# A change to a kernel

A Trainium2 kernel in raw Bass. Each change is traced through the code before it is run; then its result is given, and at the end why.

## The inputs

From the reference program:

~~~python
D_MODEL = 1024
BATCH = 1
SEQ = 1024
DEPTH = 2
GRID_W = 64
EPS = 1e-6
A_HEADS = 8
A_HEAD_DIM = D_MODEL // 16
A_WIDTH = A_HEADS * A_HEAD_DIM
CONV_WIDTH = 3
B_GROUPS = 4
B_GROUP_DIM = D_MODEL // 8
B_WIDTH = B_GROUPS * B_GROUP_DIM
EVEN_IN = 4 * A_WIDTH + 2 * B_WIDTH
EVEN_MIX = A_WIDTH + B_WIDTH
HEAD_DIM = 128
N_HEADS = D_MODEL // HEAD_DIM
N_KV_HEADS = N_HEADS // 4
Q_WIDTH = N_HEADS * HEAD_DIM
KV_WIDTH = N_KV_HEADS * HEAD_DIM
ODD_IN = 2 * Q_WIDTH + 2 * KV_WIDTH
ROPE_THETA = 10000.0
Q_BLOCK = 128
N_EVEN = (DEPTH + 1) // 2
N_ODD = DEPTH // 2
DEPTH_2 = 1
D_MIX = 2 * D_MODEL
D_POOL = D_MIX // 2
D_MLSTM = D_MIX - D_POOL
POOL_WINDOWS = (2, 4, 8, 16)
N_POOL_GROUPS = len(POOL_WINDOWS)
POOL_GROUP_DIM = D_POOL // N_POOL_GROUPS
N_HEADS_2 = 4
HEAD_DIM_2 = D_MLSTM // N_HEADS_2
QKV_BLOCK = 4
N_QKV_BLOCKS = D_MLSTM // QKV_BLOCK
CONV_WIDTH_2 = 5
CHUNK = 128
N_DIRS = 2
NEG_INF = -1e30
_drawn_inputs = setup_inputs
def setup_inputs(seed=0):
    out = dict(first_inputs(seed))
    for name, value in second_inputs(seed + 1).items():
        if name != "x":
            out[name + "_2"] = value
    return out
def setup_inputs(seed=0):
    import zlib
    import numpy as np
    out = dict(_drawn_inputs(seed))
    spreads = {}
    factors = {'norm_odd': 8.0, 'q_gain': 8.0, 'k_gain': 8.0, 'conv_b_2': 4.996}
    for name, (base, spread) in spreads.items():
        noise = np.random.default_rng([zlib.crc32(name.encode()), seed]).standard_normal(out[name].shape)
        drawn = base * np.exp(spread * noise) if base else spread * noise
        out[name] = __import__('jax').numpy.asarray(drawn.astype(out[name].dtype))
    for name, factor in factors.items():
        out[name] = (out[name] * factor).astype(out[name].dtype)
    return out
~~~

## The kernel

This version passes the check below. Parts that the changes do not touch are left out, as marked.

~~~python
from contextlib import ExitStack
import numpy as np
import concourse.bass as bass
from concourse import mybir
P = 128
S = 1024
D = 1024
KT = D // P
HALF = 512
EPS = 1e-6
F32 = mybir.dt.float32
F32R = mybir.dt.float32r
# ... lines 13 to 17 left out
HEADS, KV_HEADS = 8, 2
# ... lines 19 to 22 left out
PAD = 8
MH = 4
MD = 256
VE = MD + 1
CH = S // P
NDIR = 2
# ... lines 29 to 31 left out
BASE = np.cumsum([0, EVEN_IN, EVEN_OUT, ODD_IN, ODD_OUT, SEC_IN, SEC_OUT]).tolist()
# ... lines 33 to 41 left out
def linker(eng, step):
    count = {}
    def link(instruction, semaphore=None):
        semaphore = step if semaphore is None else semaphore
        instruction.then_inc(semaphore, 1)
        count[id(semaphore)] = count.get(id(semaphore), 0) + 1
        eng.wait_ge(semaphore, count[id(semaphore)])
    def signal(semaphore):
        eng.sem_inc(semaphore, 1)
        count[id(semaphore)] = count.get(id(semaphore), 0) + 1
    return link, signal
def build(nc, x_t, weight_units, channel_params, ident_in, dft_d, dft_s, rope, edge, masks, block_mask,
          qkv_blocks, gate_w, gate_b, pool_w, reset_mask, out):
    ctx = ExitStack()
    with ctx:
        def sem(name):
            return ctx.enter_context(nc.semaphore(name))
# ... lines 59 to 81 left out
        ones = keep("ones", [P, P])
# ... lines 83 to 94 left out
        phase_start = at[0]
# ... lines 96 to 114 left out
        q_hi = keep("q_hi", [P, 2, S], F32R)
        q_lo = keep("q_lo", [P, 2, S], F32R)
# ... lines 117 to 124 left out
        sz_q = keep("sz_q", [P, 2, S])
        q_raw = keep("q_raw", [P, 2, S])
        sq_b = keep("sq_b", [P, S])
        rstd_b = keep("rstd_b", [P, S])
# ... lines 129 to 148 left out
        pw_sb = keep("pw_sb", [P, 2, 2, MD])
# ... lines 150 to 159 left out
        k_tok = keep("k_tok", [P, 2, CH, MD])
        bm_b = keep("bm_b", [P, NDIR, S])
# ... lines 162 to 168 stand in the diff
        blocks_e = keep("blocks_e", [P, 3, KT, 4])
        bmask_e = keep("bmask_e", [P, 32])
        mask_sb = keep("mask_sb", [P, NDIR, P])
        g_tok = keep("g_tok", [P, CH, 32])
        decay_b = keep("decay_b", [P, 2 * MH, CH])
        small = keep("small", [P, NDIR, 4])
# ... lines 175 to 195 left out
        out_e = keep("out_e", [P, 2, S])
        mz_sb = keep("mz_sb", [P, 2, S])
        at[0] = op_start
        o_hi = keep("o_hi", [P, 2 * KT, S], F32R)
        assert at[0] == phase_start
        xf = keep("xf", [P, KT, S])
        o_lo = keep("o_lo", [P, 2 * KT, S], F32R)
# ... lines 203 to 205 left out
        pair = [ctx.enter_context(nc.psum_tensor(f"pair{i}", [P, S], F32)) for i in range(2)]
        aux = ctx.enter_context(nc.psum_tensor("aux", [P, 4 * HALF], F32))
# ... lines 208 to 214 left out
        pair_free = [sem(f"pair_free{i}") for i in range(2)]
# ... lines 216 to 222 left out
        y_made = sem("y_made")
# ... lines 224 to 228 left out
        qsq, qstat, qrstd, qr_ready = sem("qsq"), sem("qstat"), sem("qrstd"), sem("qr_ready")
        raw_ready = sem("raw_ready")
        qhi_ready, q_ready = sem("qhi_ready"), sem("q_ready")
        bg_done, bg_free = sem("bg_done"), sem("bg_free")
# ... lines 233 to 249 left out
        bm_loaded, bm_ready = sem("bm_loaded"), sem("bm_ready")
        prep_done, prep_act, ones_made = sem("prep_done"), sem("prep_act"), sem("ones_made")
# ... lines 252 to 257 stand in the diff
        JOBS = BASE[5] + KT
        def job_of(unit):
# ... lines 260 to 264 left out
        OP0 = {"even": 0, "y1": KT, "odd": 2 * KT, "y2": 3 * KT, "in": 4 * KT, "y3": 5 * KT}
        UNIT0 = {"even": BASE[0], "y1": BASE[1], "odd": BASE[2], "y2": BASE[3], "in": BASE[4], "y3": BASE[5]}
        Y0 = {"y1": 0, "y2": KT, "y3": 2 * KT}
        Y_DRAM = {"y1": y1_dram, "y2": y2_dram, "y3": y3_dram}
        THROUGH = {"y1": KT - 2, "y2": KT - 1, "y3": 2 * KT - 2}
        STORED = {"y1": (0, 0), "y2": (3, 3), "y3": (7, 6)}
        def stored(layer, n):
            return 16 * (STORED[layer][n % 2] + n // 2 + 1)
        def back(layer, k):
# ... lines 274 to 279 stand in the diff
        @block.sync
        def _(sp):
# ... lines 282 to 288 left out
            def store_y(layer, n, buf):
                if n < THROUGH[layer]:
                    sp.wait_ge(y_made, Y0[layer] + n + 1)
                    sp.dma_start(Y_DRAM[layer][n], buf[:, n % 2, :]).then_inc(y_stored[n % 2], 16)
            def load_y(layer, k, buf, slots):
                sp.wait_ge(y_stored[k % 2], stored(layer, k))
                if k >= slots:
                    sp.wait_ge(op_ready, OP0[layer] + k - slots + 1)
# ... lines 297 to 306 left out
            for j in range(AB):
# ... lines 308 to 310 left out
                if j == 2:
                    sp.wait_ge(op_ready, KT)
                    for k in range(THROUGH["y1"]):
# ... lines 314 to 318 left out
            sp.wait_ge(op_ready, OP0["odd"] + KT)
            sp.wait_ge(x_stored, 16 * KT)
            sp.dma_start(rope_sb[:, :, :], rope).then_inc(rope_in, 16)
            for h in range(HEADS):
# ... lines 323 to 329 stand in the diff
                    for k in range(KT):
                        sp.dma_start(xc[:, k, :], x1_dram[k]).then_inc(x_loaded[k], 16)
            weights_to(BASE[3] + 4)
            sp.wait_ge(op_ready, OP0["y2"] + KT)
# ... lines 334 to 355 left out
            sp.wait_ge(y_made, Y0["y3"] + KT)
# ... lines 357 to 388 left out
            def load_bm(h):
                if h >= 1:
                    sp.wait_ge(wt_made, NDIR * h)
# ... lines 392 to 394 left out
            def load_mz(h):
                for t in range(2):
                    if h >= 1:
                        sp.wait_ge(y_made, Y0["y3"] + KT + 2 * h + t - 1)
# ... lines 399 to 405 left out
            for h in range(MH):
                if h + 1 < MH:
                    load_bm(h + 1)
                else:
                    sp.wait_ge(prep_done, 8 * MH)
                    sp.wait_ge(y_made, Y0["y3"] + KT + 2 * (MH - 2))
# ... lines 412 to 424 left out
            for k in range(KT):
                sp.wait_ge(op_ready, OP0["y3"] + max(q for q in range(THROUGH["y3"]) if q % KT == k) + 1)
                sp.dma_start(xf[:, k, :], x2_dram[k]).then_inc(x_loaded[k], 16)
            sp.wait_ge(op_ready, OP0["y3"] + 2 * KT)
# ... lines 429 to 431 left out
            for k in range(KT):
                sp.wait_ge(out_made, k + 1)
                sp.dma_start(out[k], xf[:, k, :]).then_inc(out_stored[k % 2], 16)
# ... lines 435 to 437 left out
        def _(pool):
# ... lines 439 to 450 left out
            for h in range(MH):
                pool.wait_ge(bm_loaded, 32 * (h + 1))
                for d in range(NDIR):
                    rows = bm_b[:, d, :].rearrange("p (c s) -> p c s", c=CH)
                    pool.tensor_tensor(rows, rows, mask_sb[:, d, :].unsqueeze(1).broadcast_to([P, CH, P]),
                                       ALU.add).then_inc(bm_ready, 1)
# ... lines 457 to 459 left out
        def _(pe):
            def unit(u, job, hi, lo, layer, kt0=0, wait_operand=False, first=True, last=True):
                pe.wait_ge(w_split, u + 1)
                if first and job >= 2:
                    pe.wait_ge(pair_free[job % 2], job // 2)
                acc = pair[job % 2]
                for k in range(KT):
                    if wait_operand:
                        pe.wait_ge(op_ready, OP0[layer] + kt0 + k + 1)
# ... lines 469 to 485 left out
            def fft_channels(j):
# ... lines 487 to 491 left out
                else:
                    pe.wait_ge(y_made, 2 * j - 1)
# ... lines 494 to 521 left out
            def v_transpose(g):
# ... lines 523 to 525 left out
                for t in range(QT):
                    mm = pe.transpose(aux[:, 2 * HALF + t * P:2 * HALF + (t + 1) * P],
                                      prob[:, g, t * P:(t + 1) * P], ident[:, :])
                mm.then_inc(vtr_done, 1)
            for g in range(KV_HEADS):
# ... lines 531 to 535 left out
                else:
                    pe.wait_ge(qrstd, g)
                for half in range(2):
                    cols = slice(half * HALF, (half + 1) * HALF)
# ... lines 540 to 554 stand in the diff
                    for n, (w, x) in enumerate(((wh, op_hi), (wh, op_lo), (wl, op_hi))):
                        mm = pe.matmul(bank, w, x[:, k, cols], start=(k == 0 and n == 0),
                                       stop=(k == KT - 1 and n == 2))
                if part == 1:
# ... lines 559 to 571 stand in the diff
                b = (t % 2) * S
                g = h // GROUP
                rows = slice(i * P, (i + 1) * P)
                for n, (a, k) in enumerate(((q_hi, k_hi), (q_hi, k_lo), (q_lo, k_hi))):
                    for half in range(2):
                        cols = slice(half * HALF, (half + 1) * HALF)
                        mm = pe.matmul(aux[:, b + half * HALF:b + (half + 1) * HALF],
                                       a[:, h % 2, rows], k[:, g, cols],
                                       start=(n == 0), stop=(n == 2))
                mm.then_inc(s_done, 1)
            def turn(t):
                pe.wait_ge(p_ready, t + 1)
# ... lines 584 to 590 stand in the diff
                mm.then_inc(t_done, 1)
            def weigh_values(m):
                pe.wait_ge(pt_ready, 2 * m + 2)
# ... lines 594 to 596 left out
                for k in range(QT):
                    for n, (v, p) in enumerate(((v_hi, pt_hi), (v_hi, pt_lo), (v_lo, pt_hi))):
# ... lines 599 to 624 stand in the diff
            pe.wait_ge(yq_done, 4 * HEADS)
            for e in range(KT):
                unit(BASE[3] + e, BASE[3] + e, op_hi, op_lo, "y2", wait_operand=(e == 0))
                if e == 1:
                    pe.wait_ge(bdt_ready, 3 * KT)
                    for i in range(3 * KT):
                        t, which = i // 3, i % 3
                        pos = (t if which < 2 else KT + t) * 16
                        mm = pe.matmul(aux[:, pos:pos + 16], bdt[:, i, :], gw_sb[:, which * KT + t, :],
                                       start=(which != 1), stop=(which != 0))
# ... lines 635 to 656 left out
            for g in range(4):
                for i in range(4):
# ... lines 659 to 661 left out
                    if i >= 2:
# ... lines 663 to 665 left out
                        if 2 * g + m >= 1:
                            pe.wait_ge(y_made, Y0["y3"] + 2 * g + m)
# ... lines 668 to 681 left out
            pe.wait_ge(pair_free[(BASE[5] - 1) % 2], (BASE[5] - 1) // 2 + 1)
            pe.wait_ge(pair_free[(BASE[5] - 2) % 2], (BASE[5] - 2) // 2 + 1)
            def prepare(h, n):
                if h == 0 and n >= 2:
                    pe.wait_ge(prep_act, n - 1)
                if h >= 1 and n >= 1:
                    pe.wait_ge(prep_act, 8 * h + n)
# ... lines 689 to 695 stand in the diff
                        cols = slice(half * HALF, (half + 1) * HALF)
                        mm = pe.matmul(o[:, cols], bd[:, n // 2, 2 * h + n % 2, :],
                                       c_rows[:, 2 * h + n % 2, cols], start=True, stop=True)
                else:
                    for c in range(4):
                        chunk = 4 * (n % 2) + c
                        for i in range(2):
# ... lines 703 to 706 left out
                            mm = pe.matmul(o[:, c * MD + i * P:c * MD + (i + 1) * P], x,
# ... lines 708 to 725 left out
            for h in range(MH):
                for m in range(NDIR * CH):
# ... lines 728 to 731 left out
                    if m == 0:
                        pe.wait_ge(wt_made, NDIR * (h + 1))
                    if g >= 2:
                        pe.wait_ge(h_done, g - 1)
                    mm = pe.matmul(pair[0][:, d * HALF:d * HALF + VE], kw_t[:, h % 2, d, c * P:(c + 1) * P],
                                   v_tok[:, h % 2, c, :], start=True, stop=True)
                    if n >= 1:
                        pe.wait_ge(state_ready, NDIR * ((CH - 1) * h + n - 1) + d + 1)
# ... lines 740 to 744 left out
                    if n < CH - 1:
# ... lines 746 to 748 left out
                        for i in range(2):
                            o = aux[:, 2 * HALF + i * HALF:2 * HALF + i * HALF + VE]
                            mm = pe.matmul(o, k_w[:, d, i * P:(i + 1) * P], v_tok[:, h % 2, c, :],
                                           start=True, stop=True)
                        mm.then_inc(upd_done, 1)
# ... lines 754 to 756 left out
                        head_scores(h + 1)
                    if h >= 1 and m in TURN_AT:
# ... lines 759 to 771 stand in the diff
                         wait_operand=(e == 0), first=(i == 0), last=(i == 1))
            norm_stats(3, acc_f, aux[:, 0:S])
        @block.scalar
        def _(act):
            link, signal = linker(act, act_step)
            def norm_squares(n, x, sq, acc, x0=None):
                for k in range(KT):
                    if x0 is None:
# ... lines 780 to 794 left out
            def y_hi(layer, k, src, hi):
# ... lines 796 to 798 left out
                else:
                    act.wait_ge(y_made, Y0[layer] + k + 1)
# ... lines 801 to 805 left out
            for j in range(AB):
# ... lines 807 to 821 left out
                link(act.activation(spec[:, :, :].rearrange("p a b -> p (a b)"), aux[:, :],
                                     ACT.Copy), spec_ready)
                wait_job(act, u + 3)
                if j >= 1:
                    act.wait_ge(y_made, 2 * j - 1)
                link(act.activation(sz_b[:, :], pair[(u + 3) % 2][:, :], ACT.Silu), szb_ready)
                signal(pair_free[(u + 3) % 2])
# ... lines 829 to 831 left out
                link(act.activation(y_a[:, 1, :], pair[(u + 5) % 2][:, :], ACT.Silu), sza_ready)
                signal(pair_free[(u + 5) % 2])
            for k in range(KT):
                y_hi("y1", k, stage_y[:, k, :] if k < THROUGH["y1"] else y_a[:, k % 2, :], op_hi)
            act.wait_ge(op_ready, OP0["y1"] + KT)
            norm_squares(1, xa, sq_a, acc_a, 0)
            norm_rstd(2, aux[:, 0:S], rstd_a)
            act.wait_ge(unit_done, BASE[2])
# ... lines 840 to 860 stand in the diff
            whole = slice(0, S)
            for g in range(KV_HEADS):
                u = BASE[2] + 2 * g
                wait_job(act, u)
                raw(g, pair[u % 2][:, :], whole)
                signal(pair_free[u % 2])
                u = BASE[2] + 2 * g + 1
# ... lines 868 to 879 stand in the diff
                u = BASE[2] + 4 + 2 * h
                if c == 0:
# ... lines 882 to 897 stand in the diff
                    act.wait_ge(bg_done, 2 * h + 2)
                    if h >= 2:
# ... lines 900 to 906 stand in the diff
            def gate_silu(h):
                link(act.activation(sz_q[:, h % 2, :], sz_q[:, h % 2, :], ACT.Silu), szq_ready)
            def exponentials(t):
# ... lines 910 to 912 left out
                link(act.activation(prob[:, t % 2, :], aux[:, (t % 2) * S:(t % 2 + 1) * S], ACT.Exp,
                                     bias=stat_b[:, t % 2, 0:1], scale=SCORE_SCALE,
                                     accum_out=stat_b[:, t % 2, 1:2]), exp_done)
            def turned(t):
# ... lines 917 to 919 left out
                link(act.activation(pt_hi[:, :, (t % 2) * P:(t % 2 + 1) * P],
                                     pair[0][:, :].rearrange("p (k q) -> p k q", k=QT),
# ... lines 922 to 929 stand in the diff
            z_half(0, 1)
            for t in range(QT * HEADS):
# ... lines 932 to 943 stand in the diff
                    z_half(h + 1, i // 2 - 2)
                if i == 0:
                    gate_silu(h)
                if not beside and i >= 1:
                    y_hi("y2", i - 1, q_raw[:, (i - 1) % 2, :], op_hi)
# ... lines 949 to 955 left out
            act.wait_ge(op_ready, OP0["in"] + KT)
# ... lines 957 to 969 left out
            for g in range(4):
# ... lines 971 to 983 left out
                for i in range(2):
# ... lines 985 to 987 left out
                    if n >= 1:
                        act.wait_ge(y_made, Y0["y3"] + n)
# ... lines 990 to 1012 left out
            for t in range(KT):
                u = BASE[4] + 24 + t
                wait_job(act, u)
                if t < 2:
                    act.wait_ge(y_stored[t], stored("y3", KT - 2 + t))
# ... lines 1018 to 1025 left out
            def take(h, n):
                act.wait_ge(prep_done, 8 * h + n + 1)
                if h >= 2 and n == 0:
                    act.wait_ge(ab_done, NDIR * CH * (h - 1))
                    act.wait_ge(upd_done, NDIR * (CH - 1) * (h - 1))
                    act.wait_ge(kw_ready, NDIR * (CH - 1) * (h - 1))
                src = aux[:, S:2 * S] if h == 0 and n % 2 else aux[:, 0:S]
# ... lines 1033 to 1038 left out
                else:
                    act.wait_ge(ones_made, 1)
                    dst = v_tok[:, b, chunks, 0:MD]
                    src = src.rearrange("p (c d) -> p c d", c=4)
                link(act.activation(dst, src, ACT.Copy), prep_act)
            def decayed(h, q):
# ... lines 1045 to 1047 left out
                if c == 0:
                    act.wait_ge(bm_ready, NDIR * h + d + 1)
# ... lines 1050 to 1061 left out
            for q in range(NDIR * CH):
                decayed(0, q)
            for h in range(MH):
                for m in range(NDIR * CH):
                    d = m % 2
                    g = NDIR * CH * h + m
                    act.wait_ge(ab_done, g + 1)
                    if g >= 2:
                        act.wait_ge(h_done, g - 1)
                    link(act.activation(num_a[:, d, :], pair[0][:, d * HALF:d * HALF + VE],
                                         ACT.Copy), acp_ready)
                    if h + 1 < MH and PREP_AT <= m < PREP_AT + 8:
                        take(h + 1, m - PREP_AT)
                    if h >= 1 and m == 0:
                        head_factor(h - 1)
                    if h + 1 < MH and 2 <= m < 10:
# ... lines 1078 to 1084 stand in the diff
            norm_rstd(5, aux[:, 0:S], rstd_f)
        @block.vector
        def _(dve):
            link, signal = linker(dve, dve_step)
            def low_part(lo, full, hi, done):
                link(dve.tensor_tensor(lo, full, hi, ALU.subtract), done)
            def norm_apply(n, x, stage, rstd, gain, hn0, op0):
                dve.wait_ge(rstd_ready, n + 1)
                for k in range(KT + 1):
                    if k < KT:
                        link(dve.scalar_tensor_tensor(out=stage[:, k % 2, :], in0=x[:, k, :], scalar=gain(k),
                                               in1=rstd[:, :], op0=ALU.mult, op1=ALU.mult), hn_ready)
                    if k >= 1:
                        low(k - 1, stage[:, (k - 1) % 2, :], op0)
            def low(k, full, op0, hi=None, lo=None):
                dve.wait_ge(hi_ready, op0 + k + 1)
                low_part((op_lo if lo is None else lo)[:, k, :], full,
                         (op_hi if hi is None else hi)[:, k, :], op_ready)
# ... lines 1103 to 1174 left out
            def add_residual(unit0, k, x):
                job = unit0 + k
                wait_job(dve, job)
                link(dve.tensor_tensor(x[:, k, :], pair[job % 2][:, :], x[:, k, :], ALU.add), x_done)
                signal(pair_free[job % 2])
# ... lines 1180 to 1184 left out
            norm_apply(1, xa, stage_a, rstd_a, lambda k: col("norm_odd", k), KT, OP0["odd"])
            dve.wait_ge(x_stored, 16 * KT)
            dve.wait_ge(op_ready, OP0["odd"] + KT)
            dve.wait_ge(rope_in, 16)
            def rotate(r, gain, cols):
                dve.wait_ge(raw_ready, r + 1)
                for n in range(2):
                    link(dve.scalar_tensor_tensor(out=q_raw[:, n, cols], in0=q_raw[:, n, cols],
# ... lines 1193 to 1216 stand in the diff
                    dve.wait_ge(exp_done, t - 1)
                link(dve.reduce_max(stat_b[:, t % 2, 2:3], aux[:, (t % 2) * S:(t % 2 + 1) * S], AX.X))
                link(dve.tensor_scalar(stat_b[:, t % 2, 0:1], stat_b[:, t % 2, 2:3], -SCORE_SCALE, None,
                                ALU.mult), neg_ready)
            def normalise(t):
                dve.wait_ge(exp_done, t + 1)
                link(dve.reciprocal(stat_b[:, t % 2, 3:4], stat_b[:, t % 2, 1:2]))
                link(dve.tensor_scalar(prob[:, t % 2, :], prob[:, t % 2, :], stat_b[:, t % 2, 3:4], None,
                                ALU.mult), p_ready)
            def turned_low(t):
                dve.wait_ge(pt_hi_ready, t + 1)
                cols = slice((t % 2) * P, (t % 2 + 1) * P)
                low_part(pt_lo[:, :, cols], pair[0][:, :].rearrange("p (k q) -> p k q", k=QT),
                         pt_hi[:, :, cols], pt_ready)
            def gate_values(n):
# ... lines 1232 to 1237 left out
                cols = slice(m * 2 * P, (m + 1) * 2 * P)
                link(dve.tensor_tensor(y_b[:, h % 2, cols], pair[1][:, HALF:HALF + 2 * P],
                                sz_q[:, h % 2, cols], ALU.mult), yq_done)
                if m == 3:
# ... lines 1242 to 1248 stand in the diff
            for t in range(QT * HEADS):
                h, i = t // QT, t % QT
                beside = h + 1 < HEADS
                if t + 1 < QT * HEADS:
                    normalise(t + 1)
                turned_low(t)
                if t + 2 < QT * HEADS:
                    maxima(t + 2)
                if t >= 2 and t % 2 == 0:
# ... lines 1258 to 1265 stand in the diff
            low(KT - 1, y_b[:, (KT - 1) % 2, :], OP0["y2"])
            dve.wait_ge(consts_d, 80)
            def block_diagonal(dst, blocks, mask, done=None):
                link(dve.tensor_tensor(dst.rearrange("p (m o) -> p m o", o=4),
                                       blocks.unsqueeze(1).broadcast_to([P, 32, 4]),
                                       mask[:, :].unsqueeze(2).broadcast_to([P, 32, 4]), ALU.mult), done)
# ... lines 1272 to 1286 left out
            dve.wait_ge(op_ready, OP0["in"] + KT)
# ... lines 1288 to 1306 left out
            for g, w in enumerate(WINDOWS):
                left = (w - 1) // 2
                right = w - 1 - left
                for i in range(2):
                    n = 2 * g + i
                    dve.wait_ge(px_ready, n + 1)
                    src, length, span, b = pool_pad[:, :], S + 2 * PAD, 1, 0
                    while span < w:
# ... lines 1315 to 1317 left out
                        src, b, span = conv_acc[:, b, :], 1 - b, 2 * span
# ... lines 1319 to 1328 left out
                for i in range(2):
# ... lines 1330 to 1332 left out
                    if n >= 2:
                        dve.wait_ge(y_stored[n % 2], stored("y3", n - 2))
# ... lines 1335 to 1384 left out
            def weigh_scores(h, d):
                dve.wait_ge(st_done, h + 1)
                dve.wait_ge(e_ready, NDIR * CH * h + CH * (d + 1))
                link(dve.tensor_tensor(kw_t[:, h % 2, d, :], aux[:, 0:S], bm_b[:, d, :], ALU.mult), wt_made)
            def weigh_keys(h, m):
# ... lines 1390 to 1396 left out
                if ks >= 2:
                    dve.wait_ge(upd_done, ks - 1)
# ... lines 1399 to 1401 left out
            def finish(h, m):
# ... lines 1403 to 1407 left out
                if n < CH - 1:
                    dve.wait_ge(upd_done, ks + 1)
# ... lines 1410 to 1416 left out
                dve.wait_ge(acp_ready, g + 1)
                num = num_a[:, d, :]
                if n >= 1:
                    dve.wait_ge(ab_done, g + 1)
                    link(dve.scalar_tensor_tensor(out=num, in0=pair[1][:, d * HALF:d * HALF + VE],
                                                scalar=g_tok[:, c, 8 + r:9 + r], in1=num,
                                                op0=ALU.mult, op1=ALU.add))
                link(dve.tensor_scalar(small[:, d, 2:3], num[:, MD:VE], -1.0, g_tok[:, c, 24 + r:25 + r],
                                     ALU.mult, ALU.max))
                link(dve.tensor_tensor(small[:, d, 0:1], small[:, d, 2:3], num[:, MD:VE], ALU.max))
                link(dve.reciprocal(small[:, d, 1:2], small[:, d, 0:1]))
                if n < CH // 2:
                    link(dve.tensor_scalar(h_tok[h][:, c, :], num[:, 0:MD], small[:, d, 1:2], None,
                                    ALU.mult), h_done)
                else:
                    link(dve.scalar_tensor_tensor(out=h_tok[h][:, c, :], in0=num[:, 0:MD],
                                           scalar=small[:, d, 1:2], in1=h_tok[h][:, c, :],
                                           op0=ALU.mult, op1=ALU.add), h_done)
                    link(dve.bn_stats(bn6[:, c, :], h_tok[h][:, c, :]))
            def norm_step(h, c):
                if c == 0:
                    dve.wait_ge(rh_ready, h + 1)
                link(dve.tensor_scalar(h_tok[h][:, c, :], h_tok[h][:, c, :], bn2[:, c, 0:1],
# ... lines 1440 to 1453 stand in the diff
                weigh_scores(0, d)
            for h in range(MH):
                weigh_keys(h, 0)
                for m in range(NDIR * CH):
                    if m + 1 < NDIR * CH:
                        weigh_keys(h, m + 1)
                    finish(h, m)
                    if h + 1 < MH and 0 <= m - WEIGHTS_AT < NDIR:
# ... lines 1462 to 1478 stand in the diff
                link(dve.scalar_tensor_tensor(out=xf[:, k, :], in0=xf[:, k, :], scalar=col("final_norm", k),
                                       in1=rstd_f[:, :], op0=ALU.mult, op1=ALU.mult))
            for k in range(KT):
                add_residual(BASE[5], k, xf)
# ... lines 1483 to 1486 left out
            for k in range(KT):
                link(dve.scalar_tensor_tensor(out=xf[:, k, :], in0=xf[:, k, :], scalar=col("norm_out", k),
                                       in1=rstd_f[:, :], op0=ALU.mult, op1=ALU.mult), out_made)
def _tables():
# ... lines 1491 to 1493 left out
    scale = 1.0 / np.sqrt(S * P)
# ... lines 1495 to 1522 left out
def _units(w, blocks):
    out = []
    for b in blocks:
        cols, k0 = b if isinstance(b, tuple) else (b, 0)
        part = w[k0 * P:(k0 + KT) * P][:, cols]
# ... lines 1528 to 1583 left out
~~~

## The check

Each version is built for the chip and then run in the instruction-level simulator with its race detector on. The run must end, and the outputs must be finite and agree with the reference within bounds. A version can fail by a data race, a semaphore race, a deadlock, NaN or inf, wrong values, a read of memory that it has not written, or a refusal by the build. The simulator fills memory that was never written with NaN and refuses most reads of bytes that still belong to an earlier tile.

## Change 1, to the kernel above

~~~diff
--- before.py
+++ after.py
@@ -162,7 +162,7 @@
         state = keep("state", [P, NDIR, 2, VE])
         num_a = keep("num_a", [P, NDIR, VE])
         assert at[0] <= phase_start
-        h_tok = [nc.alloc_sbuf_tensor_at(f"h_tok{h}", [P, CH, MD], F32, offset=phase_start + 8 * h * (S + 4))
+        h_tok = [nc.alloc_sbuf_tensor_at(f"h_tok{h}", [P, CH, MD], F32, offset=phase_start + 8 * h * S)
                  for h in range(MH)]
         at[0] = phase_start + 4 * KT * (2 * S + 4)
         bd = keep("bd", [P, 3, KT, P])
@@ -252,6 +252,7 @@
         st_done, e_ready, wt_made, ab_done = sem("st_done"), sem("e_ready"), sem("wt_made"), sem("ab_done")
         kw_ready, upd_done, state_ready, acp_ready, h_done = (
             sem("kw_ready"), sem("upd_done"), sem("state_ready"), sem("acp_ready"), sem("h_done"))
+        ht_read = sem("ht_read")
         bn_ready, rh_ready, ln_done, ht_done = sem("bn_ready"), sem("rh_ready"), sem("ln_done"), sem("ht_done")
         mz_in = [sem(f"mz_in{i}") for i in range(2)]
         out_made, out_stored = sem("out_made"), [sem(f"out_stored{i}") for i in range(2)]
@@ -274,6 +275,11 @@
             before = {"y1": 0, "y2": int(k < THROUGH["y1"]),
                       "y3": int(k % KT < THROUGH["y1"]) + int(k % KT < THROUGH["y2"])}[layer]
             return 16 * (before + k // KT + 1)
+        def side_bank(h, n):
+            if h >= 1:
+                return pair[1][:, 0:HALF]
+            return (pair[1][:, 0:HALF], pair[1][:, HALF:S], aux[:, 0:HALF], aux[:, HALF:S],
+                    pair[0][:, 0:HALF], pair[0][:, HALF:S])[n]
         PREP_AT, SCORES_AT, WEIGHTS_AT, LN_AT, TURN_AT = 1, 9, 10, 2, (12, 14)
         ROWS_AT = 3
         block = ctx.enter_context(nc.Block())
@@ -323,7 +329,7 @@
                 weights_to(min(BASE[2] + 11 + 2 * h, BASE[3] + 3))
                 store_y("y2", h, y_b)
                 if h == HEADS - 2:
-                    sp.wait_ge(q_ready, KV_HEADS + 2 * HEADS)
+                    sp.wait_ge(q_ready, KV_HEADS + HEADS)
                     for k in range(THROUGH["y2"]):
                         load_y("y2", k, q_raw, 2)
                     sp.wait_ge(s_done, QT * HEADS)
@@ -540,15 +546,14 @@
                     mm = pe.matmul(aux[:, cols], ones[:, :], sq_b[:, cols], start=True, stop=True)
                 mm.then_inc(qstat, 1)
                 v_transpose(g)
-            bank = pair[1][:, 0:HALF]
             def piece(h, which, c, part):
                 u = BASE[2] + 4 + 2 * h + which
                 cols = slice(c * HALF, (c + 1) * HALF)
+                bank = side_bank(h, 4 * which + c)
                 if part == 0:
                     pe.wait_ge(w_split, u + 1)
-                    n = 6 * h + (2 * c if which == 0 else 4 + c)
-                    if n >= 1:
-                        pe.wait_ge(bg_free, n)
+                    if h >= 1:
+                        pe.wait_ge(bg_free, 6 * h + 4 * which + c)
                 for k in range(4 * part, 4 * part + 4):
                     wh = w_hi[:, u % 2, k * P:(k + 1) * P]
                     wl = w_lo[:, u % 2, k * P:(k + 1) * P]
@@ -559,13 +564,16 @@
                     mm.then_inc(bg_done if c == 0 else unit_done, 1)
             def q_stats(h, c):
                 pe.wait_ge(qsq, KV_HEADS + 2 * h + c + 1)
-                pe.wait_ge(bg_free, 6 * h + 2 * c + 1)
-                pe.matmul(bank, ones[:, :], sq_b[:, c * HALF:(c + 1) * HALF],
+                if h >= 1:
+                    pe.wait_ge(bg_free, 6 * h + 2 + c)
+                else:
+                    pe.wait_ge(qrstd, KV_HEADS)
+                pe.matmul(side_bank(h, 2 + c), ones[:, :], sq_b[:, c * HALF:(c + 1) * HALF],
                           start=True, stop=True).then_inc(qstat, 1)
             def scores(t):
                 h, i = t // QT, t % QT
                 if i == 0:
-                    pe.wait_ge(q_ready, KV_HEADS + 2 * h + 2)
+                    pe.wait_ge(q_ready, KV_HEADS + h + 1)
                     pe.wait_ge(v_ready, KV_HEADS)
                 if t >= 2:
                     pe.wait_ge(exp_done, t - 1)
@@ -584,7 +592,7 @@
                 if t >= 1:
                     pe.wait_ge(pt_ready, t)
                 else:
-                    pe.wait_ge(pair_free[0], (BASE[2] + 4) // 2)
+                    pe.wait_ge(bg_free, 6)
                 for k in range(QT):
                     mm = pe.transpose(pair[0][:, k * P:(k + 1) * P],
                                       prob[:, t % 2, k * P:(k + 1) * P], ident[:, :])
@@ -599,26 +607,33 @@
                         mm = pe.matmul(pair[1][:, HALF:HALF + 2 * P], v[:, g, k, :], p[:, k, :],
                                        start=(k == 0 and n == 0), stop=(k == QT - 1 and n == 2))
                 mm.then_inc(pv_done, 1)
+            pe.wait_ge(pair_free[0], (BASE[2] + 4) // 2)
             pe.wait_ge(pair_free[1], (BASE[2] + 4) // 2)
             for c in range(2):
                 piece(0, 0, c, 0)
                 piece(0, 0, c, 1)
-                q_stats(0, c)
             piece(0, 1, 0, 0)
+            q_stats(0, 0)
+            q_stats(0, 1)
             piece(0, 1, 0, 1)
             scores(0)
             scores(1)
             piece(0, 1, 1, 0)
             piece(0, 1, 1, 1)
+            BESIDE = {0: [(0, 0, 0)], 1: [(0, 0, 1)], 2: [(0, 1, 0)], 3: [(0, 1, 1)],
+                      5: [(1, 0, 0), (1, 0, 1)], 6: [(1, 1, 0)], 7: [(1, 1, 1)]}
             for t in range(QT * HEADS):
                 h, i = t // QT, t % QT
                 turn(t)
-                if h + 1 < HEADS and i in (2, 4):
-                    q_stats(h + 1, i // 2 - 1)
+                if h + 1 < HEADS and i == 4:
+                    q_stats(h + 1, 0)
                 if t + 2 < QT * HEADS:
                     scores(t + 2)
                 if h + 1 < HEADS:
-                    piece(h + 1, i // 4, i // 2 % 2, i % 2)
+                    if i == 4:
+                        q_stats(h + 1, 1)
+                    for which, c, part in BESIDE.get(i, []):
+                        piece(h + 1, which, c, part)
                 if i % 2:
                     weigh_values(t // 2)
             pe.wait_ge(pt_ready, QT * HEADS)
@@ -689,7 +704,7 @@
                 if h >= 1 and n == 0:
                     pe.wait_ge(wt_made, NDIR * h)
                     if h >= 3:
-                        pe.wait_ge(y_made, Y0["y3"] + KT + 2 * (h - 2))
+                        pe.wait_ge(ht_read, 2 * (h - 2))
                 o = aux[:, S:2 * S] if h == 0 and n % 2 else aux[:, 0:S]
                 if n < 4:
                     for half in range(2):
@@ -759,13 +774,14 @@
                         if m == TURN_AT[0]:
                             pe.wait_ge(wt_made, NDIR * min(h + 2, MH))
                         else:
-                            pe.wait_ge(y_made, Y0["y3"] + KT + 2 * (h - 1) + 1)
+                            pe.wait_ge(ht_read, 2 * h - 1)
                         turn_head(h - 1, TURN_AT.index(m), aux[:, 0:S])
-            pe.wait_ge(y_made, Y0["y3"] + KT + 2 * (MH - 1))
+            pe.wait_ge(ht_read, 2 * (MH - 1))
             pe.wait_ge(state_ready, NDIR * (CH - 1) * MH)
             for i in range(2):
                 turn_head(MH - 1, i, aux[:, i * S:(i + 1) * S])
-            pe.wait_ge(y_made, Y0["y3"] + 2 * KT)
+            pe.wait_ge(acp_ready, NDIR * CH * MH)
+            pe.wait_ge(h_done, NDIR * CH * MH)
             for e in range(KT):
                 for i in range(2):
                     unit(BASE[5] + 2 * e + i, BASE[5] + e, o_hi, o_lo, "y3", kt0=KT * i,
@@ -840,21 +856,19 @@
             split_norm(KT, stage_a, op_hi)
             act.wait_ge(op_ready, OP0["odd"] + KT)
             act.wait_ge(x_stored, 16 * KT)
-            def raw(r, src, cols):
-                if r >= 1:
-                    act.wait_ge(q_ready, min(r, max(KV_HEADS, r - 1)))
+            def raw(n, src, cols):
+                if n >= 1:
+                    act.wait_ge(q_ready, n)
                 half = P // 2
                 link(act.activation(sq_b[:, cols], src, ACT.Square), qsq)
                 link(act.activation(q_raw[:, 0, cols], src, ACT.Copy))
                 link(act.activation(q_raw[0:half, 1, cols], src[half:P], ACT.Copy))
                 link(act.activation(q_raw[half:P, 1, cols], src[0:half], ACT.Copy))
                 signal(raw_ready)
-            def head_rstd(r, src, cols, freed=None):
-                act.wait_ge(qstat, r + 1)
+            def head_rstd():
+                link(act.activation(rstd_b[:, :], rstd_b[:, :], ACT.Exp, scale=-0.5), qrstd)
+            def head_ln(src, cols):
                 link(act.activation(rstd_b[:, cols], src, ACT.Ln, bias=eps_col[:, :], scale=1.0 / P))
-                if freed is not None:
-                    signal(freed)
-                link(act.activation(rstd_b[:, cols], rstd_b[:, cols], ACT.Exp, scale=-0.5), qrstd)
             def split_hi(r, dst, cols):
                 act.wait_ge(qr_ready, r + 1)
                 link(act.activation(dst, q_raw[:, 0, cols], ACT.Copy), qhi_ready)
@@ -868,12 +882,13 @@
                 wait_job(act, u)
                 link(act.activation(prob[:, g, :], pair[u % 2][:, :], ACT.Copy), vt_ready)
                 signal(pair_free[u % 2])
-                head_rstd(g, aux[:, 0:S], whole)
+                act.wait_ge(qstat, g + 1)
+                head_ln(aux[:, 0:S], whole)
+                head_rstd()
                 split_hi(g, k_hi[:, g, :], whole)
                 act.wait_ge(vtr_done, g + 1)
                 link(act.activation(v_hi[:, g, :, :].rearrange("p a b -> p (a b)"),
                                      aux[:, 2 * HALF:4 * HALF], ACT.Copy), vhi_ready)
-            bank = pair[1][:, 0:HALF]
             def columns(c):
                 return slice(c * HALF, (c + 1) * HALF)
             def q_raw_half(h, c):
@@ -882,16 +897,25 @@
                     act.wait_ge(bg_done, 2 * h + 1)
                 else:
                     act.wait_ge(unit_done, u + 1)
-                raw(KV_HEADS + 2 * h + c, bank, columns(c))
+                raw(KV_HEADS + h, side_bank(h, c), columns(c))
                 signal(bg_free)
                 if c == 1:
                     signal(pair_free[u % 2])
-            def q_rstd_half(h, c):
-                head_rstd(KV_HEADS + 2 * h + c, bank, columns(c), bg_free)
-            def q_hi_half(h, c):
+            def q_sums(h, c):
+                act.wait_ge(qstat, KV_HEADS + 2 * h + c + 1)
+                bank = side_bank(h, 2 + c)
+                if c == 0:
+                    link(act.activation(rstd_b[:, columns(0)], bank, ACT.Copy))
+                    signal(bg_free)
+                else:
+                    head_ln(bank, columns(1))
+                    signal(bg_free)
+                    head_ln(rstd_b[:, columns(0)], columns(0))
+                    head_rstd()
+            def q_hi_head(h):
                 if h >= 2:
                     act.wait_ge(s_done, QT * (h - 1))
-                split_hi(KV_HEADS + 2 * h + c, q_hi[:, h % 2, columns(c)], columns(c))
+                split_hi(KV_HEADS + h, q_hi[:, h % 2, :], whole)
             def z_half(h, c):
                 u = BASE[2] + 5 + 2 * h
                 if c == 0:
@@ -900,7 +924,7 @@
                         act.wait_ge(yq_done, 4 * (h - 1))
                 else:
                     act.wait_ge(unit_done, u + 1)
-                link(act.activation(sz_q[:, h % 2, columns(c)], bank, ACT.Copy))
+                link(act.activation(sz_q[:, h % 2, columns(c)], side_bank(h, 4 + c), ACT.Copy))
                 signal(bg_free)
                 if c == 1:
                     signal(pair_free[u % 2])
@@ -922,8 +946,9 @@
                                      ACT.Copy), pt_hi_ready)
             for c in range(2):
                 q_raw_half(0, c)
-                q_rstd_half(0, c)
-                q_hi_half(0, c)
+            for c in range(2):
+                q_sums(0, c)
+            q_hi_head(0)
             z_half(0, 0)
             exponentials(0)
             exponentials(1)
@@ -932,12 +957,14 @@
                 h, i = t // QT, t % QT
                 beside = h + 1 < HEADS
                 turned(t)
-                if beside and i in (2, 4):
-                    q_rstd_half(h + 1, i // 2 - 1)
+                if beside and i == 4:
+                    q_sums(h + 1, 0)
                 if t + 2 < QT * HEADS:
                     exponentials(t + 2)
-                if beside and i in (3, 5):
-                    q_hi_half(h + 1, i // 2 - 1)
+                if beside and i == 4:
+                    q_sums(h + 1, 1)
+                if beside and i == 5:
+                    q_hi_head(h + 1)
                 if beside and i in (1, 3):
                     q_raw_half(h + 1, i // 2)
                 if beside and i in (5, 7):
@@ -1078,7 +1105,8 @@
                         decayed(h + 1, 2 * (m - 2))
                         decayed(h + 1, 2 * (m - 2) + 1)
             head_factor(MH - 1)
-            act.wait_ge(y_made, Y0["y3"] + 2 * KT)
+            act.wait_ge(h_done, NDIR * CH * MH)
+            act.wait_ge(upd_done, NDIR * (CH - 1) * MH)
             for k in range(2 * KT):
                 y_hi("y3", k, xf[:, k % KT, :] if k < THROUGH["y3"] else out_e[:, k % 2, :], o_hi)
             norm_squares(3, xf, sq_f, acc_f, 2 * KT)
@@ -1193,24 +1221,24 @@
                                                   scalar=col(gain, n), in1=rope_sb[:, n, cols],
                                                   op0=ALU.mult, op1=ALU.mult))
                 link(dve.tensor_tensor(q_raw[:, 0, cols], q_raw[:, 0, cols], q_raw[:, 1, cols], ALU.add))
-                dve.wait_ge(qrstd, r + 1)
-                link(dve.tensor_tensor(q_raw[:, 0, cols], q_raw[:, 0, cols], rstd_b[:, cols], ALU.mult),
-                     qr_ready)
+            def scale_head(n):
+                dve.wait_ge(qrstd, n + 1)
+                link(dve.tensor_tensor(q_raw[:, 0, :], q_raw[:, 0, :], rstd_b[:, :], ALU.mult), qr_ready)
             def split_lo(r, lo, hi, cols):
                 dve.wait_ge(qhi_ready, r + 1)
                 low_part(lo, q_raw[:, 0, cols], hi, q_ready)
             whole = slice(0, S)
             for g in range(KV_HEADS):
                 rotate(g, "k_gain", whole)
+                scale_head(g)
                 split_lo(g, k_lo[:, g, :], k_hi[:, g, :], whole)
                 dve.wait_ge(vhi_ready, g + 1)
                 low_part(v_lo[:, g, :, :].rearrange("p a b -> p (a b)"), aux[:, 2 * HALF:4 * HALF],
                          v_hi[:, g, :, :].rearrange("p a b -> p (a b)"), v_ready)
             def q_rotate_half(h, c):
                 rotate(KV_HEADS + 2 * h + c, "q_gain", slice(c * HALF, (c + 1) * HALF))
-            def q_lo_half(h, c):
-                cols = slice(c * HALF, (c + 1) * HALF)
-                split_lo(KV_HEADS + 2 * h + c, q_lo[:, h % 2, cols], q_hi[:, h % 2, cols], cols)
+            def q_lo_head(h):
+                split_lo(KV_HEADS + h, q_lo[:, h % 2, :], q_hi[:, h % 2, :], whole)
             def maxima(t):
                 dve.wait_ge(s_done, t + 1)
                 if t >= 2:
@@ -1242,7 +1270,8 @@
                     signal(y_made)
             for c in range(2):
                 q_rotate_half(0, c)
-                q_lo_half(0, c)
+            scale_head(KV_HEADS)
+            q_lo_head(0)
             maxima(0)
             maxima(1)
             normalise(0)
@@ -1258,8 +1287,9 @@
                     gate_values(t // 2 - 1)
                 if beside and i in (2, 4):
                     q_rotate_half(h + 1, i // 2 - 1)
-                if beside and i in (3, 5):
-                    q_lo_half(h + 1, i // 2 - 1)
+                if beside and i == 5:
+                    scale_head(KV_HEADS + h + 1)
+                    q_lo_head(h + 1)
                 if not beside and i >= 1:
                     low(i - 1, q_raw[:, (i - 1) % 2, :], OP0["y2"])
             gate_values(4 * HEADS - 1)
@@ -1440,14 +1470,17 @@
                                       rstd_h[:, c:c + 1], ALU.subtract, ALU.mult))
                 if c == CH - 1:
                     signal(ln_done)
-            def head_out(h, i, src):
+            def out_skip(h, i):
                 n = 2 * h + i
                 if h >= 1:
                     dve.wait_ge(y_stored[i], stored("y3", KT + 2 * h - 2 + i))
                 link(dve.tensor_scalar(out_e[:, i, :], c_rows[:, n, :], col("skip", n), None, ALU.mult))
+            def out_gain(h, i, src):
+                n = 2 * h + i
                 dve.wait_ge(ht_done, n + 1)
                 link(dve.scalar_tensor_tensor(out=out_e[:, i, :], in0=src, scalar=col("mh_norm", n),
-                                            in1=out_e[:, i, :], op0=ALU.mult, op1=ALU.add))
+                                            in1=out_e[:, i, :], op0=ALU.mult, op1=ALU.add), ht_read)
+            def out_gate(h, i):
                 dve.wait_ge(mz_in[i], 16 * (h + 1))
                 link(dve.tensor_tensor(out_e[:, i, :], out_e[:, i, :], mz_sb[:, i, :], ALU.mult), y_made)
             for d in range(NDIR):
@@ -1462,17 +1495,34 @@
                         weigh_scores(h + 1, m - WEIGHTS_AT)
                     if h >= 1 and LN_AT <= m < LN_AT + CH:
                         norm_step(h - 1, m - LN_AT)
-                    if h >= 1 and m - 1 in TURN_AT:
-                        head_out(h - 1, TURN_AT.index(m - 1), aux[:, 0:S])
+                    if h >= 1:
+                        for i in range(2):
+                            if m == TURN_AT[i] - 2:
+                                out_skip(h - 1, i)
+                            if m == TURN_AT[i]:
+                                out_gain(h - 1, i, aux[:, 0:S])
+                            if m == TURN_AT[i] + 1:
+                                out_gate(h - 1, i)
                 for c in range(CH):
                     link(dve.bn_aggr(bn2[:, c, :], bn6[:, c, :]))
                 signal(bn_ready)
+            def y_low(k):
+                low(k, xf[:, k % KT, :] if k < THROUGH["y3"] else out_e[:, k % 2, :], OP0["y3"], o_hi, o_lo)
+            for i in range(2):
+                out_skip(MH - 1, i)
+            y_low(0)
             for c in range(CH):
                 norm_step(MH - 1, c)
+            for k in (1, 2):
+                y_low(k)
             for i in range(2):
-                head_out(MH - 1, i, aux[:, i * S:(i + 1) * S])
-            for k in range(2 * KT):
-                low(k, xf[:, k % KT, :] if k < THROUGH["y3"] else out_e[:, k % 2, :], OP0["y3"], o_hi, o_lo)
+                out_gain(MH - 1, i, aux[:, i * S:(i + 1) * S])
+            for k in range(3, 6):
+                y_low(k)
+            for i in range(2):
+                out_gate(MH - 1, i)
+            for k in range(6, 2 * KT):
+                y_low(k)
             dve.wait_ge(r_loaded, 16)
             for k in range(KT):
                 dve.wait_ge(x_loaded[k], 48)
~~~

### Trace

1. Hunks in order.
- `h_tok` stride goes from 8*(S+4) to 8*S bytes.
- New semaphore `ht_read`.
- `side_bank` gives head 0 six banks and later heads one.
- sp waits `q_ready` at KV_HEADS+HEADS.
- PE `piece`, `q_stats` and `turn` use new `bg_free` counts, `scores` a new `q_ready` count, and `BESIDE` is a new schedule.
- PE `prepare`, `turn_head` and the tail wait on `ht_read`, `acp_ready`, `h_done` instead of `y_made`.
- Act: `raw` per head, `head_ln`/`head_rstd`, `q_sums`, `q_hi_head`; y3 starts after `h_done` and `upd_done`.
- DVE: `scale_head`, `q_lo_head`; `head_out` splits into `out_skip`, `out_gain`, `out_gate`; `y_low` is interleaved.

2. `h_tok` bytes. One tile is 8*256*4 = 8192 bytes, and the stride is 8*1024 = 8192. Do tiles overlap? No, they abut and end at phase_start+32768. `xf` is [P,8,1024] F32, 32768 bytes from phase_start, and `o_lo` follows. The old last tile ended at 3*8224+8192 = 32864, inside `o_lo` row 0; the new one does not. That matters because `y_low(0)` now precedes `norm_step(MH - 1, c)`. Each `h_tok[h]` is now exactly `xf` rows 2h and 2h+1. The old layout suggests rows of S+4 elements under it, with head h at 8224h; the new tile h ends at 8192(h+1), below 8224(h+1), so it would touch no later head's rows. The allocation of those rows is left out.

3. Head 0 banks. Q halves go to both halves of pair[1], sums to aux banks 0 and 1, z halves to pair[0]. Are they free? PE first waits `pair_free[0]` and `pair_free[1]` at (BASE[2]+4)//2. For aux, `pe.wait_ge(qrstd, KV_HEADS)` follows act's `head_ln(aux[:, 0:S], whole)` of g=1, since the Exp that increments `qrstd` comes after that linked Ln. `scores(0)` overwrites aux[0:S] only after `q_ready` 3, which needs `scale_head(2)`, hence act's reads of both sums. `scores(1)` uses aux[S:2S] after `v_ready` 2. `turn(0)` writes pair[0] after `bg_free` 6, when both z halves are copied. Closed.

4. Head 0 order. PE: q c0, q c1, z c0 part 0, both stats, z c0 part 1, scores 0 and 1, z c1. Act: raw 0, raw 1, sums 0, sums 1, q_hi, z c0, exp 0, exp 1, z c1. `z_half(0,0)` needs `bg_done` 2, issued by PE before `scores(0)`. The exponentials need the scores, and z c1 follows on both sides. No cycle. The stats between the two parts of z c0 target aux, so their `start=True` clears bits in another bank and not the open sum in pair[0].

5. `bg_free` for h>=1. Act signals raw0, raw1, sum0, sum1, z0, z1: six per head, in that order. The PE waits are q c: 6h+c; stats c: 6h+2+c; z c: 6h+4+c. For h=1 these are 6, 7, 8, 9, 10, 11, each equal to the previous user having been copied. The same holds for h=7: 42 to 47. One bank is used serially, and z starts at i=5, after both stats at i=4, so no accumulation is broken. `weigh_values` uses pair[1] from HALF, a different bank.

6. Beside schedule, head 1 during head 0. PE ends q c0 at i=1 and q c1 at i=3; act takes raw at i=1 and i=3, waiting `bg_done` 3 and `unit_done`. At i=4 PE runs stats 0, scores(t+2), stats 1, and act runs sums 0, exponentials(t+2), sums 1. Stats 1 waits `bg_free` 9, signalled before act's exponentials. At i=5 DVE runs `maxima(7)` before `scale_head`, so act's exponentials(7) do not hang; act then runs q_hi, and DVE's q_lo gives `q_ready` 4. PE's `scores(8)` at i=6 waits 3+1 = 4. Closed.

7. Counts per head. `qsq`, `qstat` and `raw_ready` stay two per q head: 2+2h+c+1. `qrstd`, `qr_ready`, `qhi_ready`, `q_ready` are now one per head, and the waits for q head h's own increment use KV_HEADS+h+1. `raw(n)` waits `q_ready` n, so `q_raw` and `sq_b` of the head before are fully read. Could `rstd_b` be overwritten early? Act's `split_hi` of the earlier head waited `qr_ready`, whose instruction reads `rstd_b`. Closed. The sp total is 2+8 = 10 increments, equal to KV_HEADS+HEADS. `q_hi` slot reuse keeps `s_done` QT*(h-1).

8. `ht_read`: one increment per `out_gain`, 2 per head. At TURN_AT[1] PE waits 2h-1, which is head h-1's half 0. `prepare(3)` waits 2, head 0 fully read, and that was the last turn before it. The tail waits 6. `out_gain` now runs at DVE m=12, directly after `finish(h, 12)`. Does PE at m=12 need DVE m=13? Its waits cover `weigh_keys` up to m and `state_ready` up to m-1, so no. `ln_done` comes at m=9 and `wt_made` at m=11. Closed.

9. Early `out_skip`. It writes `out_e[:, i, :]` at m=10 and 12 after `y_stored` of the head two before, whose `out_gate` ran in the previous iteration. sp's store loop is partly left out, but nothing printed makes that store depend on the present iteration's m>=10. `out_gain` takes one PSUM input and SBUF operands, legal for VectorE.

10. Tail. Act writes `o_hi` once `h_done` = 64 and `upd_done` = 56. Who still reads bytes below phase_start? `state` and `kw_t` reads are covered by `ab_done` 64, which act waited for; `num_a` is last read in the `h_done` instruction. `bn2` and `rstd_h` are still read by `norm_step`; their addresses are left out. PE starts units after `acp_ready` 64 (pair[0] read) and `h_done` 64 (pair[1] read). `norm_stats` on aux comes after all operands, hence after `out_gain`.

11. `y_low` hoisting. Rows 0 to 5 of `o_lo` end at phase_start+32768+24576 = 57344, below the `bd` region at 65664. `out_skip(3, i)` has already read `c_rows` 6 and 7. Is there a cycle? `y_low(0..3)` need `xf` rows 0 to 3, loaded from `y_made` KT+4. `y_low(4)` and `y_low(5)` need `xf` rows 4 and 5, which are exactly `h_tok[2]`, free at KT+6. Head 2's `out_gate` at m=15 supplies that. Rows 6 and 7 hold `h_tok[3]`, and `y_low` takes them only after `out_gate(3, i)`. The split at 6 fits a wait of KT+6.

12. Weighing. No fault is certain in the printed lines. The riskiest new access is `o_lo` row 0 written before `norm_step(3, c)`; the 8*h*S stride closes it by ending `h_tok[3]` where `o_lo` begins. The remaining doubts are sp's unseen load waits (a hang) and the place of `bn2` and `rstd_h` (a race). The forecast is a pass.

Verdict before the run: it passes the check (chance of passing: 80 in 100).

### Result

The version passed the check.

## Why change 1 passed

A near version read memory that it had not written, or went out of bounds:

~~~text
RuntimeError: Attempt to read data for sbuf tensor h_tok3_126 (id: 83) accessed memory that's potentially conflicting with
  - o_lo_154 (line 73, 
~~~

From that version to this one:

~~~diff
--- before.py
+++ after.py
@@ -163,5 +163,5 @@
         num_a = keep("num_a", [P, NDIR, VE])
         assert at[0] <= phase_start
-        h_tok = [nc.alloc_sbuf_tensor_at(f"h_tok{h}", [P, CH, MD], F32, offset=phase_start + 8 * h * (S + 4))
+        h_tok = [nc.alloc_sbuf_tensor_at(f"h_tok{h}", [P, CH, MD], F32, offset=phase_start + 8 * h * S)
                  for h in range(MH)]
         at[0] = phase_start + 4 * KT * (2 * S + 4)
~~~

The easiest place to break is the new tail on the Vector engine. `y_low(0)` now writes row 0 of `o_lo` before `norm_step(MH - 1, c)` reads `h_tok[3]`, and Act no longer waits for the last head's `y_made` before it starts the y3 operands.

The line that keeps it right is `offset=phase_start + 8 * h * S`. One `h_tok` tile is CH*MD*4 = 8192 bytes, so the four end at phase_start + 32768. `xf` also takes 32768 bytes from phase_start, and `o_lo` is kept next, so the regions meet without sharing a byte.

The near version differs only there. With `8 * h * (S + 4)` head 3 starts at 24672 and ends at 32864, which puts 96 bytes per partition (the last 24 floats of chunk 7) inside `o_lo` row 0. Its message names a read of `h_tok3` that conflicts with `o_lo`; likely the reader is `norm_step(MH - 1, 7)` after `y_low(0)`, since the message does not give the instruction.

In the kernel before the change the same overlap was harmless. Every `low` into `o_lo` came after the last `norm_step` and `head_out`, and Act waited for `y_made` at `Y0["y3"] + 2 * KT`.

The rule comes from the code's offsets and is confirmed by the message.

On a chip. No chip run of this version is shown, and a pass in the simulator leaves that open.

The trace in hindsight. The forecast was right. Step 2 decided it: tile and stride both 8192, old end 32864 against `o_lo` at 32768, and the link to the hoisted `y_low(0)`. Step 12 names that same access and line, and the near version's message confirms it.

Among the steps resting on unprinted lines are step 10 (addresses of `bn2` and `rstd_h`), step 9 (part of sp's store loop) and step 11 (sp's loads of `xf` rows 4 and 5, where KT+6 was inferred). The pass settles these for the simulator: no hang in the tail and no race reported there.

To carry over. When a change moves writes into a later phase's buffer ahead of the last reads of an aliased earlier buffer, add up the byte end of every aliased tile against the new buffer's start, because an overlap that the old order made harmless becomes live.
